# A change to a kernel

A Trainium2 kernel in Tile. Each change is traced through the code before it is run; then its result is given, and at the end why.

## The inputs

From the reference program:

~~~python
D_MODEL = 1024
BATCH = 1
SEQ = 512
DEPTH = 2
N_META = 16
DN_HEADS = 4
DN_DK = 128
DN_DV = 128
DN_KEY = DN_HEADS * DN_DK
DN_VAL = DN_HEADS * DN_DV
CONV_W = 4
CHUNK = 64
SA_HEADS = 8
SA_DH = 64
SA_W = SA_HEADS * SA_DH
IDX_HEADS = 8
IDX_DH = 64
K_MAX = 256
Q_BLOCK = 128
ROPE_THETA = 10000.0
MIX_W = DN_VAL + SA_W
N_GROUPS = 4
EXP_PER_GROUP = 8
N_EXPERTS = N_GROUPS * EXP_PER_GROUP
TOP_K_IN_GROUP = 2
D_EXPERT = 256
DEEPNORM_ALPHA = (2.0 * DEPTH) ** 0.25
DEEPNORM_BETA = (8.0 * DEPTH) ** -0.25
SPLIT_SIZES = (DN_KEY, DN_KEY, DN_VAL, DN_VAL, DN_HEADS, DN_HEADS,
               SA_W, SA_W, SA_W, IDX_HEADS * IDX_DH, IDX_DH, IDX_HEADS)
SPLIT_POINTS = tuple(int(s) for s in np.cumsum(SPLIT_SIZES)[:-1])
D_IN_PROJ = int(sum(SPLIT_SIZES))
VALUE_COLS = (2, 8)
kernel_name = 'hybrid_deltanet_dsa_hmoe'
F32 = jnp.float32
_drawn_inputs = setup_inputs
def setup_inputs(seed: int = 0) -> dict:
    key = jax.random.key(seed)
    ks = jax.random.split(key, 20)
    nrm = lambda k, shape, s: jax.random.normal(k, shape, F32) * s
    d_sc = D_MODEL ** -0.5
    col_scale = np.concatenate([np.full((s,), DEEPNORM_BETA if i in VALUE_COLS else 1.0, np.float32)
                                for i, s in enumerate(SPLIT_SIZES)])
    dt = jnp.exp(jax.random.uniform(ks[5], (DEPTH, DN_HEADS), F32, math.log(1e-3), math.log(1e-1)))
    return {
        'x': nrm(ks[0], (BATCH, SEQ, D_MODEL), 1.0),
        'meta_tokens': nrm(ks[1], (N_META, D_MODEL), 1.0),
        'w_in': nrm(ks[2], (DEPTH, D_MODEL, D_IN_PROJ), d_sc) * jnp.asarray(col_scale),
        'conv_w': nrm(ks[3], (DEPTH, CONV_W, 2 * DN_KEY + DN_VAL), CONV_W ** -0.5),
        'a_log': jnp.log(jax.random.uniform(ks[4], (DEPTH, DN_HEADS), F32, 1.0, 16.0)),
        'dt_bias': dt + jnp.log(-jnp.expm1(-dt)),
        'dn_norm_g': 1.0 + nrm(ks[6], (DEPTH, DN_DV), 0.02),
        'w_out': nrm(ks[7], (DEPTH, MIX_W, D_MODEL), MIX_W ** -0.5 * DEEPNORM_BETA),
        'ln1_g': 1.0 + nrm(ks[8], (DEPTH, D_MODEL), 0.02),
        'ln1_b': nrm(ks[9], (DEPTH, D_MODEL), 0.02),
        'w_grp': nrm(ks[10], (DEPTH, D_MODEL, N_GROUPS), d_sc),
        'b_grp': nrm(ks[11], (DEPTH, N_GROUPS), 0.01),
        'w_rtr': nrm(ks[12], (DEPTH, D_MODEL, N_EXPERTS), d_sc),
        'b_rtr': nrm(ks[13], (DEPTH, N_EXPERTS), 0.01),
        'w1': nrm(ks[14], (DEPTH, N_EXPERTS, D_MODEL, D_EXPERT), d_sc),
        'w3': nrm(ks[15], (DEPTH, N_EXPERTS, D_MODEL, D_EXPERT), d_sc),
        'w2': nrm(ks[16], (DEPTH, N_EXPERTS, D_EXPERT, D_MODEL), D_EXPERT ** -0.5 * DEEPNORM_BETA),
        'ln2_g': 1.0 + nrm(ks[17], (DEPTH, D_MODEL), 0.02),
        'ln2_b': nrm(ks[18], (DEPTH, D_MODEL), 0.02),
    }
def setup_inputs(seed=0):
    import zlib
    import numpy as np
    out = dict(_drawn_inputs(seed))
    spreads = {}
    factors = {'dn_norm_g': 8.0, 'b_grp': 5.812, 'b_rtr': 6.286}
    for name, (base, spread) in spreads.items():
        noise = np.random.default_rng([zlib.crc32(name.encode()), seed]).standard_normal(out[name].shape)
        drawn = base * np.exp(spread * noise) if base else spread * noise
        out[name] = __import__('jax').numpy.asarray(drawn.astype(out[name].dtype))
    for name, factor in factors.items():
        out[name] = (out[name] * factor).astype(out[name].dtype)
    return out
~~~

## The kernel

This version passes the check below. Parts that the changes do not touch are left out, as marked.

~~~python
import contextlib
import itertools
import math
from contextlib import ExitStack
import concourse.bass as bass
import concourse.tile as tile
from concourse import mybir
from concourse.bass import ds
from concourse._compat import with_exitstack
F32 = mybir.dt.float32
F32R = mybir.dt.float32r
BF = mybir.dt.bfloat16
I32 = mybir.dt.int32
AF = mybir.ActivationFunctionType
OP = mybir.AluOpType
# ... lines 16 to 18 left out
P = 128
T = 528
NT = 5
OFF = [0, 16, 144, 272, 400]
CNT = [16, 128, 128, 128, 128]
D = 1024
KT = 8
HALF = 264
DEPTH = 2
MISC = 116
ALPHA = (2.0 * DEPTH) ** 0.25
TKB = 1536.0
NEG = -1e30
GONE = -3e38
# ... lines 33 to 39 stand in the diff
C_TK = C_TOK + 5
C_REV = C_TK + 20
C_ST = C_REV + 32
C_TH = C_ST + 128
N_CST = C_TH + 8
def _mm(nc, out, lhsT, rhs, start=True, stop=True):
    return nc.tensor.matmul(out, lhsT=lhsT, rhs=rhs, start=start, stop=stop)
@with_exitstack
def trunk(ctx, tc, a, out, dbg=None, depth=DEPTH, stop=None):
# ... lines 49 to 55 left out
    wpool = ctx.enter_context(tc.tile_pool(name="weights", bufs=3))
    tpool = ctx.enter_context(tc.tile_pool(name="temps", bufs=8))
    mpool = ctx.enter_context(tc.tile_pool(name="mats", bufs=2))
    spool = ctx.enter_context(tc.tile_pool(name="small", bufs=2))
# ... lines 60 to 64 left out
    def unit(name, dt=F32):
        return upool.tile([P, 4 * T], dt, name=name, tag="u")
    def temp(name, tag="t"):
        return tpool.tile([P, T + 3], F32, name=name, tag=tag, bufs={"t": 5, "r": 2}[tag])
# ... lines 69 to 75 left out
    def warm(n):
        p = po_("warm")
        for _ in range(n):
# ... lines 79 to 83 left out
    def rotary():
        ru = unit("ru")
# ... lines 86 to 88 left out
    def residual():
        hu = [unit(f"hu{j}") for j in range(2)]
        return [h0] + [hu[(t - 1) // 2][:, (t - 1) % 2 * D:(t - 1) % 2 * D + D] for t in range(1, NT)], hu
    def fetch(h, src, tiles=range(1, NT)):
# ... lines 93 to 113 left out
    def bcast(src, l, n, name, pool=spool):
# ... lines 115 to 117 left out
    def row_bcast(t):
        for j in range(2):
            c = slice(512 * j, 512 * j + 512)
            p = pa("lnp")
            _mm(nc, p, ones[0:1], t[0:1, c])
            nc.scalar.copy(t[:, c], p)
    def row_quarters(dst, norm, l):
        for q in range(4):
            src = a["lnq"][l, norm, q:q + 1]
            nc.sync.dma_start(dst[32 * q:32 * q + 32, 0:D // 2],
                              bass.AP(tensor=src.tensor, offset=src.offset, ap=[[0, 32], [1, D // 2]]))
    def rpow(dst, src, expo, w, n=P):
        return nc.gpsimd.tensor_tensor(dst, src, expo[:n, :w], op=OP.pow)
    def transposed(t, emit):
        n = CNT[t]
        for j in range(2):
            p = (pa, pb)[j]("tp")
            for k in range(4):
                ins = nc.tensor.transpose(p[:, k * P:k * P + n], h[t][:n, (4 * j + k) * P:(4 * j + k + 1) * P],
                                          ident[:n, :n])
            emit(j, p.rearrange("p (k c) -> p k c", k=4)[:, :, :n])
        return ins
    def split(hi, lo, src, lo_engine):
        return nc.scalar.copy(hi, src), lo_engine.tensor_tensor(lo, src, hi, op=OP.subtract)
    def transposed_h(tiles, hh, hl):
        last = []
        for t in tiles:
            def emit(j, p, t=t):
                sl = (slice(None), slice(None), slice(OFF[t], OFF[t] + CNT[t]))
                hi = hh[j].rearrange("p (k c) -> p k c", k=4)[sl]
                lo = hl[j].rearrange("p (k c) -> p k c", k=4)[sl]
                last[:] = split(hi, lo, p, nc.vector)
            last.insert(0, transposed(t, emit))
        return last
    def transposed_meta(hh, hl):
        p = pa("tpm")
        for c in range(2):
            ins = nc.tensor.transpose(p[:, c * P:(c + 1) * P], mq[:, c * P:(c + 1) * P], ident)
        src = p[:, 0:2 * P].rearrange("p (c q r) -> p q c r", c=2, q=4)
        for j in range(2):
            hi, lo = (x[j].rearrange("p (q c t) -> p q c t", q=2, c=2)[:, :, :, 0:16] for x in (hh, hl))
            last = split(hi, lo, src[:, 2 * j:2 * j + 2, :, 0:16], nc.vector)
        return [ins, *last]
    def split_units():
        return [[unit(f"h{w}{j}", F32R) for j in range(2)] for w in "hl"]
    def weights(l, ct, m=P, src="w_in", extra=None):
        raw = wpool.tile([P, D], F32, name="wr", tag="wl", bufs=4)[:, :KT * m]
        nc.sync.dma_start(raw, a[src][l, ct][:, :KT * m])
        if extra is not None:
# ... lines 167 to 173 stand in the diff
        nc.sync.dma_start(gw, a["w_r"][l])
        lcol = spool.tile([P, 2, KT], F32, name="lcol")
        nc.sync.dma_start(lcol, a["ln1_c"][l])
        ng = spool.tile([P, 1], F32, name="ng")
        nc.sync.dma_start(ng, a["ng"][l])
        return gw, lcol, ng, bcast(a["alog"], l, 4, "alog"), bcast(a["dtb"], l, 4, "dtb"), bcast(a["b_r"], l, 36, "br")
    def scaled_router(dst, gw, lcol):
        nc.gpsimd.tensor_tensor(dst, gw, lcol[:, 0, :, None].to_broadcast([P, KT, 36]), op=OP.mult)
    def channel_sums(gw, lcol):
        part = spool.tile([P, 2, 36], F32, name="part", bufs=1)
        nc.vector.tensor_scalar(part[:, 1, :], gw[:, 0, :], lcol[:, 1, 0:1], None, op0=OP.mult)
        for k in range(1, KT):
# ... lines 186 to 191 left out
    def behind_marks():
        stack = contextlib.ExitStack()
        for ins in marks:
            stack.enter_context(tc.issue_after(ins.ins))
# ... lines 196 to 206 left out
    held = [None, None]
    for l in range(depth):
# ... lines 209 to 215 left out
        tiles_q = range(NT) if l + 1 < DEPTH else range(1, NT)
        q0 = OFF[tiles_q[0]]
        rows = T - q0
# ... lines 219 to 221 left out
        def clear_rows(i):
            if i == 0:
                cleared[:] = [unit("zr")[:, 0:zw // 2]]
# ... lines 225 to 228 left out
        cw = spool.tile([P, 48], F32, name="cw", bufs=1)
        nc.sync.dma_start(cw, a["conv"][l])
        wts, loaded = {}, []
        def load_part(pair, j, queue=nc.sync):
            w = unit(f"we{j}")
            src = (a["w13"][l, j] if j < 4 else a["w2"][l, j - 4])[2 * pair:2 * pair + 2]
            loaded[:] = [queue.dma_start(w[:, 0:2048].rearrange("p (e c) -> p e c", e=2), src.rearrange("e p c -> p e c"))]
            wts.setdefault(pair, []).append([w[:, 1024 * c:1024 * c + 1024] for c in range(2)])
# ... lines 237 to 239 left out
        def project(ct, evac, m=P, src="w_in", x=(hh, hl), c0=0, between=None, w=None):
            hi, lo = w or weights(l, ct, m, src)
            w = (T - c0) // 2
            for half in range(2):
                p = pa("pj")[:m, :w]
                cols = slice(c0 + half * w, c0 + (half + 1) * w)
                for wt, i in ((hi, 0), (hi, 1), (lo, 0)):
                    for k in range(KT):
                        xs = slice((k % 4) * T + cols.start, (k % 4) * T + cols.stop)
                        _mm(nc, p, wt[:, k * m:(k + 1) * m], x[i][k // 4][:, xs], start=(wt is hi and i == 0 and k == 0),
                            stop=(wt is lo and k == KT - 1))
                evac(cols, p)
                if half == 0 and between:
                    between()
        def project_to(ct, dst, scale=1.0, m=P, **kw):
            def evac(cols, p):
                nc.scalar.activation(dst[:m, cols], p, AF.Copy, scale=scale)
            project(ct, evac, m, **kw)
        def apply_rope(dst, raw, eng, m=P, c0=0):
            sw = temp("sw")
            for b in range(0, m, 64):
                nc.sync.dma_start(sw[b:b + 32, c0:T], raw[b + 32:b + 64, c0:T])
                nc.sync.dma_start(sw[b + 32:b + 64, c0:T], raw[b:b + 32, c0:T])
            d = dst[:m, c0:]
            nc.gpsimd.tensor_tensor(sw[:m, c0:T], sw[:m, c0:T], rope[:m, 1, c0:], op=OP.mult)
            eng.tensor_tensor(d, raw[:m, c0:T], rope[:m, 0, c0:], op=OP.mult)
            eng.tensor_tensor(d, d, sw[:m, c0:T], op=OP.add)
# ... lines 267 to 270 left out
        kx = unit("kx", F32R)
# ... lines 272 to 279 left out
        sm = spool.tile([P, NT, MISC - 64], F32, name="sm", bufs=1)
# ... lines 281 to 296 left out
        at = sm[:, :, 12:16].rearrange("p t h -> p h t")
        G = 4 * NT
# ... lines 299 to 303 left out
        nc.scalar.activation(beta, bt, AF.Tanh, scale=0.5)
        nc.vector.tensor_scalar(beta, beta, 0.5, 0.5, op0=OP.mult, op1=OP.add)
        xa = gate("xa")
        nc.vector.tensor_tensor(xa, at, hb(dtb), op=OP.add)
        ea = gate("ea")
        nc.scalar.activation(ea, xa, AF.Abs)
        nc.scalar.activation(ea, ea, AF.Exp, scale=-1.0)
# ... lines 311 to 328 left out
        with tc.issue_after(soft.ins):
# ... lines 330 to 334 left out
        split(*gr, g, nc.vector)
        gf = g.rearrange("p h t -> p (h t)")
        p = pb("gcp")
        _mm(nc, p[:, 0:G], tri, gf)
        _mm(nc, p[:, 32:32 + G], ones, gf)
# ... lines 340 to 344 left out
        nc.vector.tensor_copy(gc.rearrange("p h t -> p (h t)"), p[:, 0:G])
        ekd = gate("ekd")
        nc.vector.tensor_tensor(ekd.rearrange("p h t -> p (h t)"), p[:, 32:32 + G], gc.rearrange("p h t -> p (h t)"),
                                op=OP.subtract)
        nc.scalar.activation(ekd, ekd, AF.Exp)
        egl = gate("egl")
        nc.scalar.activation(egl.rearrange("p h t -> p (h t)"), p[:, 32:32 + G], AF.Exp)
        egc = gate("egc")
        nc.scalar.activation(egc, gc, AF.Exp)
        scores = unit("scores")
        scratch = scores[:, 1344:]
        soff = (None, 0, 144, 416, 816)
        def stacked(dst, src):
            for c in range(2):
                s, o = slice(64 * c, 64 * c + 64), slice(64 - 64 * c, 128 - 64 * c)
                nc.scalar.copy(dst[c][s], src[s])
                nc.vector.tensor_tensor(dst[c][o], src[s], dst[c][s], op=OP.subtract)
        def index_queries(j):
            raw = temp("raw")
            project_to(28 + j, raw, 0.125, c0=16)
            apply_rope(raw[:, :T], raw, nc.vector, c0=16)
            stacked(qi, raw[:, 16:T])
        def key_tiles(w):
            return ((0, w),) if w <= 512 else ((0, HALF), (HALF, w))
        def index_scores(j):
            for t in range(1, NT):
                w, o = OFF[t] + P, OFF[t]
                sc = scores[:, soff[t]:soff[t] + w]
                for c in range(2):
# ... lines 374 to 380 left out
                    if hd == 0:
                        nc.scalar.activation(sc, r, AF.Copy, scale=wi[:, t, 0:1])
# ... lines 383 to 388 left out
        def select_keys(t):
            w, o = OFF[t] + P, OFF[t]
# ... lines 391 to 398 left out
        zt = unit("zt")
# ... lines 400 to 402 left out
        def blocks(x, n=4):
            return x.rearrange("p (t c) -> p t c", t=n)
        def heads_in(hd):
            dn = unit("dn")
            for part in (1, 0, 2):
                cin = temp("cin")
                nc.gpsimd.memset(cin[:, 0:3], 0.0)
# ... lines 410 to 416 stand in the diff
                th = cin[:, :T]
                nc.scalar.activation(th, dst, AF.Tanh)
                nc.vector.scalar_tensor_tensor(dst, th, 1.0, dst, op0=OP.add, op1=OP.mult)
            return dn
        def gate_in(hd):
            zth = temp("zth")
            zs = zt[:, hd * T:(hd + 1) * T]
            def evac_z(s, p):
                nc.scalar.activation(zth[:, s], p, AF.Tanh, scale=0.5)
                nc.scalar.activation(zs[:, s], p, AF.Copy, scale=hng)
            project(12 + hd, evac_z, c0=q0)
            nc.vector.scalar_tensor_tensor(zs[:, q0:], zth[:, q0:T], 1.0, zs[:, q0:], op0=OP.add, op1=OP.mult)
        class Head:
            pass
        def square(src, dst):
            junk = mpool.tile([P, P], F32, name="junk", bufs=1)
            nc.scalar.activation(junk[:src.shape[0]], src, AF.Square, accum_out=dst)
        def prepare(hd, dn, LT, dq):
# ... lines 435 to 437 left out
            dk = unit("dk")
# ... lines 439 to 447 left out
            for t in range(1, NT):
                nc.tensor.transpose(pk[:, (t - 1) * P:t * P], k[:, OFF[t]:OFF[t] + P], ident)
# ... lines 450 to 460 left out
            for t in range(1, NT):
                s = slice((t - 1) * P, t * P)
                nc.scalar.activation(H.kg[:, s], pk[:, s], AF.Copy, scale=egc[:, hd, t:t + 1])
# ... lines 464 to 469 left out
            for t in range(1, NT):
                s = slice((t - 1) * P, t * P)
                nc.vector.scalar_tensor_tensor(dec[:, s], p[:, s], gc[:, hd, t:t + 1], maskd,
                                               op0=OP.subtract, op1=OP.add)
# ... lines 474 to 477 left out
            for t in range(1, NT):
                ks = k[:, OFF[t]:OFF[t] + P]
                _mm(nc, p[:, (t - 1) * P:t * P], ks, ks)
            for t in range(1, NT):
                s = slice((t - 1) * P, t * P)
# ... lines 483 to 493 left out
            nc.vector.scalar_tensor_tensor(H.dec0, p[:16, 0:16], gc[:16, hd, 0:1], maskd[:16, :16],
                                           op0=OP.subtract, op1=OP.add)
# ... lines 496 to 499 left out
            nc.scalar.activation(H.kd0, p[:16, 64:192], AF.Copy, scale=Bc[:16, 2, 0:1])
            nc.scalar.activation(H.vn0, p[:16, 192:320], AF.Copy, scale=nk[:16, 0:1])
            return H
        def prepare_rest(H, nq_):
            q, k, v, rk, nk = H.q, H.k, H.v, H.rk, H.nk
            p = pc("qkp")
            for t in range(1, NT):
                _mm(nc, p[:, (t - 1) * P:t * P], k[:, OFF[t]:OFF[t] + P], q[:, OFF[t]:OFF[t] + P])
            for t in range(1, NT):
                s = slice((t - 1) * P, t * P)
# ... lines 510 to 512 left out
            for t in range(1, NT):
                nc.tensor.transpose(p[:, (t - 1) * P:t * P], v[:, OFF[t]:OFF[t] + P], ident)
# ... lines 515 to 631 left out
        def recur(Hs, full, wT, qc):
# ... lines 633 to 643 left out
            for t in range(NT):
# ... lines 645 to 659 left out
                for i, H in enumerate(Hs):
# ... lines 661 to 672 left out
                    if t in tiles_q:
                        p = pc("op")
                        if t:
                            _mm(nc, p[:, 0:P], H.qe[:, s], So, start=True, stop=False)
                            _mm(nc, p[:, 0:P], H.AT[:, s], H.vnew, start=False, stop=True)
                            dst = H.qe[:, s]
                        else:
                            _mm(nc, p[:16, 0:P], H.AT0, H.vnew[:16])
                            dst = H.o0 = H.m[:16, 320:448]
                        square(p[:n, 0:P], ss[:n, hd % 2, t:t + 1])
                        nc.scalar.copy(dst, p[:n, 0:P])
                if t in tiles_q:
# ... lines 685 to 692 left out
        def finish(Hs):
            for H in Hs:
                hd = H.hd
                p = pc("otp")
                for t in tiles_q:
                    n, o = CNT[t], OFF[t]
# ... lines 699 to 709 left out
        def delta_in(hd):
            with ExitStack() as behind:
                if l and hd == 0:
                    for i in held:
                        behind.enter_context(tc.issue_after(i.ins))
                heads[hd] = heads_in(hd)
        def delta_prepare(pair):
            lx = unit("lx")
            LT, full = lx[:, 0:8 * P], lx[:, 8 * P:16 * P]
            dq = unit("dq")
            Hs = [prepare(2 * pair + i, heads.pop(2 * pair + i), LT[:, i * C4:(i + 1) * C4], dq) for i in range(2)]
# ... lines 721 to 730 left out
        def delta_finish(pair):
            finish(pairs.pop(pair)[0])
# ... lines 733 to 738 left out
        def att_queries(j):
            if j == 0:
                att["q"] = unit("qT")
            raw = temp("raw")
            project_to(16 + j, raw, -0.125, c0=q0)
            apply_rope(att["q"][:, j * T:(j + 1) * T], raw, nc.gpsimd, c0=q0)
        def att_keys(j):
            if j == 0:
                att["k"] = [unit(f"sk{c}", F32R) for c in range(2)]
            raw = temp("raw")
            project_to(20 + j, raw)
            apply_rope(raw[:, :T], raw, nc.gpsimd)
            stacked([k_[:, j * T:(j + 1) * T] for k_ in att["k"]], raw[:, :T])
        def att_values(j):
            if j == 0:
                att["v"] = unit("vk")[:, :2048].rearrange("p (t c) -> p t c", t=4), temp("vm"), temp("vmb")
                nc.gpsimd.memset(att["v"][2], 0.0)
            vk, vm, vmb = att["v"]
            raw = temp("raw")
            project_to(24 + j, raw)
# ... lines 759 to 765 stand in the diff
        chunks = [(t, i) for t in tiles_q for i in range(2)]
        parts = []
        def halves_of_queries(ci):
            return att["qs"][:, ci % 2 * 2 * T:ci % 2 * 2 * T + 1024].rearrange("p (x j c) -> p x j c", x=4, j=2)
        def query_parts(ci):
            if ci < len(chunks):
                t, i = chunks[ci]
                n, o = CNT[t], OFF[t]
                v = halves_of_queries(ci)
                src = att["q"].rearrange("p (j c) -> p j c", j=4)[:, 2 * i:2 * i + 2, o:o + n]
                for c in range(2):
                    s = slice(64 * c, 64 * c + 64)
                    nc.gpsimd.tensor_copy(v[s, c, :, :n], src[s])
                    nc.vector.tensor_copy(v[64 - 64 * c:128 - 64 * c, c, :, :n], src[s])
                    nc.gpsimd.tensor_tensor(v[s, 2 + c, :, :n], src[s], v[s, c, :, :n], op=OP.subtract)
                parts.append(v)
        def attend(t):
            if t not in tiles_q:
                return
            sk, (vk, vm, vmb) = att["k"], att["v"]
            if t == tiles_q[0]:
# ... lines 787 to 789 left out
                att["o"], att["qs"] = unit("so"), unit("qs", F32R)
                for ci in range(2):
                    v = halves_of_queries(ci)
# ... lines 793 to 796 left out
            n, o = CNT[t], OFF[t]
# ... lines 798 to 803 left out
            for hd in range(8):
# ... lines 805 to 808 left out
                if hd % 4 == 0:
                    query_parts(2 * tiles_q.index(t) + hd // 4 + 1)
                    qs = parts.pop(0)
                c = hd % 2
                for c0, c1 in key_tiles(w):
                    s, k_ = slice(c0, c1), slice(pair * T + c0, pair * T + c1)
# ... lines 815 to 822 left out
                nc.scalar.activation(lg, lg, AF.Exp, bias=st[:n, 0:1], scale=-1.0, accum_out=sums_[:n, 0, hd:hd + 1])
                nc.vector.tensor_copy(pm[:n, hd * 16:hd * 16 + 16], lg[:, 0:16])
                if t:
                    p = pa("ptp")
                    for tk in range(1, t + 1):
                        nc.tensor.transpose(p[:, (tk - 1) * P:tk * P], lg[:, OFF[tk]:OFF[tk] + P], ident)
                    pt = temp("pt")
                    (nc.scalar.copy if hd % 4 else nc.vector.tensor_copy)(pt[:, :t * P], p[:, :t * P])
                    pts.append(pt)
                if t and hd % 2:
                    for tk in range(1, t + 1):
                        for c, pt in enumerate(pts):
                            nc.tensor.matmul(po[64 * c:64 * c + 64, pair * P:pair * P + P],
                                             lhsT=vk[:, tk - 1, (hd - 1 + c) * 64:(hd + c) * 64], rhs=pt[:, (tk - 1) * P:tk * P],
# ... lines 837 to 858 left out
        mh = [unit(f"mh{j}", F32R) for j in range(2)]
        ml = [unit(f"ml{j}", F32R) for j in range(2)]
        for j, src in ((0, zt), (1, so)):
            for k in range(4):
                s = slice(k * T + q0, (k + 1) * T)
                split(mh[j][:, s], ml[j][:, s], src[:, s], nc.vector if k % 2 or j else nc.gpsimd)
# ... lines 865 to 901 left out
        for ct in range(KT):
            mo = mos[ct] = temp("mo")
            def evac(cols, p, mo=mo):
# ... lines 905 to 930 left out
        mv = spool.tile([P, NT, 2], F32, name="mv", bufs=1)
# ... lines 932 to 995 left out
        key, above = rt(32), rt(32)
# ... lines 997 to 999 left out
        nc.vector.scalar_tensor_tensor(key, above, 64.0, key, op0=OP.mult, op1=OP.add)
# ... lines 1001 to 1044 left out
        tki = spool.tile([P, 16], F32, name="tki", bufs=1)
# ... lines 1046 to 1057 left out
        def gather(pair):
            xe = wpool.tile([P, D], F32, name="xe", tag="wl", bufs=4)
            nc.gpsimd.memset(xe, 0.0)
            ins = nc.gpsimd.indirect_dma_start(
                out=xe[:, :], out_offset=None, in_=hs[:, :],
                in_offset=bass.IndirectOffsetOnAxis(ap=gix[:, pair:pair + 1], axis=0),
                bounds_check=T - q0 - 1, oob_is_err=False)
            return xe, ins
        xes = []
        for pair in range(2):
            xe, gathered = gather(pair)
            xes.append(xe)
        with tc.issue_after(gathered.ins):
            load_part(2, 3, nc.gpsimd)
        with tc.issue_after(listed.ins):
            ge = rt(4)
            nc.vector.tensor_tensor(ge, gl, over(gm, 4), op=OP.subtract)
# ... lines 1075 to 1077 left out
            nc.vector.tensor_tensor(e2, m8[:, :, 1], m8[:, :, 0], op=OP.subtract)
# ... lines 1079 to 1085 left out
        def gate_table():
            gb = spool.tile([P, 3, 2, NT], BF, name="gb", bufs=1)
            rest = spool.tile([P, 2, NT], F32, name="grest", bufs=1)
            for j in range(3):
                src = rest if j else gates
                nc.vector.tensor_copy(gb[:, j, :, :nq], src[:, :, :nq])
                if j < 2:
                    nc.vector.tensor_tensor(rest[:, :, :nq], src[:, :, :nq], gb[:, j, :, :nq], op=OP.subtract)
# ... lines 1094 to 1107 left out
            nc.vector.scalar_tensor_tensor(dest, p[:, 48:64], float(rows), tki, op0=OP.mult, op1=OP.add)
# ... lines 1109 to 1111 left out
        with tc.issue_after(listed.ins):
# ... lines 1113 to 1122 left out
        def expert_hidden(xT, ws):
# ... lines 1124 to 1126 left out
            for k in range(KT):
                for c in cs:
                    fed = _mm(nc, p1[64 * c:64 * c + 64], xT[:, k, 64 * c:64 * c + 64],
                              ws[k // 2][c][:, k % 2 * 512:k % 2 * 512 + 512], start=(k == 0), stop=(k == KT - 1))
            hid = mpool.tile([P, 2 * P], F32, name="hid", tag="vnew")[:n]
            nc.scalar.activation(hid, p1[:n, 0:2 * P], AF.Tanh, scale=0.5)
            nc.vector.scalar_tensor_tensor(hid, hid, 1.0, p1[:n, 0:2 * P], op0=OP.add, op1=OP.mult)
            nc.vector.scalar_tensor_tensor(hid, hid, 0.5, p1[:n, 2 * P:4 * P], op0=OP.mult, op1=OP.mult)
            return hid, fed
        def expert_out(hid, ws):
# ... lines 1137 to 1142 left out
            nc.scalar.copy(hidT[:, 0:2 * n], p2[:, 0:2 * n])
            p3 = [bank("yp2") for bank in (po_, pa)]
            for j in range(2):
                for f in range(2):
                    for c in cs:
                        fed = _mm(nc, p3[j][64 * c:64 * c + 64], hidT[:, f * n + 64 * c:f * n + 64 * c + 64],
                                  ws[j][c][:, 512 * f:512 * f + 512], start=(f == 0), stop=(f == 1))
            return p3, fed
        def gated(p3, gate, yh, yl, n=P):
            for j in range(2):
                p = p3[j][:n]
                done = nc.scalar.activation(yh[j][:n], p, AF.Copy, scale=gate[:n])
                nc.vector.scalar_tensor_tensor(yl[j][:n], p, gate[:n], yh[j][:n], op0=OP.mult, op1=OP.subtract)
            return done
        def gated_rows(p3, gate, y):
            done = nc.scalar.activation(y[:, 0:512], p3[0], AF.Copy, scale=gate)
            nc.vector.tensor_scalar(y[:, 512:D], p3[1], gate, None, op0=OP.mult)
            return done
        def slots(toks, tag="r"):
            G = tpool.tile([P, T + 3], F32R, name="G", tag=tag, bufs=2)
            nc.gpsimd.tensor_scalar(G[:, 0:T - q0], tid[:, 0:T - q0], toks, None, op0=OP.is_equal)
            return G
        def halves(name, tag):
            return [tpool.tile([P, T + 3], F32R, name=name, tag=tag, bufs=5)[:, 0:512] for j in range(2)]
        def transpose_rows(xe, xT):
            for j in range(2):
                p = pb("xtq")
                for k in range(4):
                    nc.tensor.transpose(p[:, k * P:(k + 1) * P], xe[:, (4 * j + k) * P:(4 * j + k + 1) * P], ident)
                for k in range(4):
                    kk, src = 4 * j + k, p[:, k * P:(k + 1) * P]
                    g_, b_ = lcol[:, 0, kk:kk + 1], lcol[:, 1, kk:kk + 1]
                    if k % 4 == 3:
                        last = nc.vector.tensor_scalar(xT[:, kk, :], src, g_, b_, op0=OP.mult, op1=OP.add)
# ... lines 1177 to 1208 stand in the diff
            for t in tiles:
                x, g_, b_ = (mq, lnq[:, 0:D // 4], lnq[:, D // 4:D // 2]) if t == 0 else (h[t], *rowed["gb"])
                nc.vector.scalar_tensor_tensor(x, x, ALPHA, g_, op0=OP.mult, op1=OP.mult)
                nc.vector.scalar_tensor_tensor(x, b_, ALPHA, x, op0=OP.mult, op1=OP.add)
        def fetch_rows():
            for t in norder:
                o = OFF[t] - q0
                if t:
                    merged[t] = unit(f"yr{t}")
                    for i in range(2):
                        nc.sync.dma_start(merged[t][:, i * D:(i + 1) * D], ytab[i * rows + o:i * rows + o + P, :])
                else:
                    merged[t] = lnwq[:, 6 * D // 4:2 * D]
                    for i in range(2):
                        for q in range(4):
                            nc.sync.dma_start(merged[t][32 * q:32 * q + 16, i * D // 4:(i + 1) * D // 4],
                                                ytab[i * rows:i * rows + 16, q * D // 4:(q + 1) * D // 4])
        def merge_rows(t):
            x, w = (h[t], D) if t else (mq, D // 4)
            for i in range(2):
                nc.vector.tensor_tensor(x, x, merged[t][:, i * w:(i + 1) * w], op=OP.add)
        for pair in range(16):
            if pair == 8 and l + 1 < depth:
                with tc.issue_after(loaded[0].ins):
                    begun = begin(l + 1)
            if pair == 2:
                lnu = unit("lnu")
                rowed["gb"] = [lnu[:, i * D:(i + 1) * D] for i in range(2)]
                for r, nm in zip(rowed["gb"], ("_g", "_b")):
                    nc.sync.dma_start(r[0:1], a["ln1" + nm][l:l + 1])
            xe = xes.pop(0)
            xT = wpool.tile([P, KT, P], F32, name="xT", tag="wl", bufs=4)
# ... lines 1241 to 1262 stand in the diff
            if pair == 4:
                with tc.issue_after(fed.ins):
                    for r in rowed["gb"]:
# ... lines 1266 to 1273 stand in the diff
                done = gated_rows(p3, gate, yw)
                nc.gpsimd.indirect_dma_start(
# ... lines 1276 to 1290 stand in the diff
        ttab = dpool.tile([1024 + P, 1], I32, name=f"ttab{l}")
        wtab = dpool.tile([1024 + P, 1], F32, name=f"wtab{l}")
        etab = dpool.tile([16, 64], I32, name=f"etab{l}")
        with tc.If(n_extra > 0):
            ov = unit("ov")
            area[:] = [ov[:, 0:T], 0]
            none = spool.tile([P, 9], I32, name="none", bufs=1)
# ... lines 1298 to 1304 left out
            ci = 0
            for s in (1, 2, 4, 8, 16):
                nc.vector.tensor_copy(cum[1 - ci][:, :s], cum[ci][:, :s])
                nc.vector.tensor_tensor(cum[1 - ci][:, s:32], cum[ci][:, s:32], cum[ci][:, :32 - s], op=OP.add)
                ci = 1 - ci
            sb = cum[1 - ci][:, :32]
            blk = ov[:, 3 * T:3 * T + 512].rearrange("p (a b) -> p a b", a=16)
            nc.vector.tensor_tensor(blk, cum[ci][:, None, :32].to_broadcast([P, 16, 32]),
# ... lines 1313 to 1319 left out
            nc.vector.tensor_tensor(sb, cum[ci][:, :32], nb, op=OP.subtract)
            toki = spool.tile([P, NT], I32, name="toki", bufs=1)
            nc.vector.tensor_scalar(toki, cst[:, C_TOK:C_TOK + NT], -float(q0), None, op0=OP.add)
            for i in range(2):
                tmp, first, slot, low = rt(32), rt(), rt(), rt()
                nc.vector.tensor_tensor(tmp, O[i], sb[:, None, :].to_broadcast([P, nq, 32]), op=OP.mult)
                nc.vector.tensor_reduce(first, tmp, axis=AX.X, op=OP.add)
                nc.vector.scalar_tensor_tensor(slot, first, 64.0, rank[:, i, :nq], op0=OP.mult, op1=OP.add)
# ... lines 1328 to 1331 left out
                for t in tiles_q:
# ... lines 1333 to 1337 left out
            with tc.For_i(0, n_extra, 1) as b:
# ... lines 1339 to 1346 left out
                tf = spool.tile([P, 1], F32, name="tf", bufs=1)
                nc.vector.tensor_copy(tf, ti)
                gi = spool.tile([P, 1], I32, name="gi", bufs=1)
                nc.vector.tensor_copy(gi, tf)
                xe = wpool.tile([P, D], F32, name="xeo", tag="wl", bufs=4)
                nc.gpsimd.memset(xe, 0.0)
                nc.gpsimd.indirect_dma_start(
                    out=xe[:, :], out_offset=None, in_=hs[:, :],
                    in_offset=bass.IndirectOffsetOnAxis(ap=gi[:, 0:1], axis=0),
                    bounds_check=T - q0 - 1, oob_is_err=False)
                xT = wpool.tile([P, KT, P], F32, name="xTo", tag="wl", bufs=4)
                transpose_rows(xe, xT)
                w = [unit(f"wo{j}")[:, 0:2048] for j in range(3)]
                for j in range(3):
                    src = a["w13"][l, 2 * j:2 * j + 2, ds(e, 1)] if j < 2 else a["w2"][l, :, ds(e, 1)]
                    nc.sync.dma_start(w[j].rearrange("p (j o c) -> p j o c", j=2, o=1), src.rearrange("j o p c -> p j o c"))
                wo = [[x[:, 1024 * j:1024 * j + 1024]] for x in w for j in range(2)]
                p3 = expert_out(expert_hidden(xT, wo[:4])[0], wo[4:])[0]
                yw = unit("ywo", F32R)
                yh = [yw[:, 0:512], yw[:, 512:D]]
                yl = halves("ylo", "t")
                gated(p3, gt, yh, yl, 64)
# ... lines 1369 to 1375 stand in the diff
            nxt = split_units()
            tables = rotary()
            spill = dpool.tile([512, D], F32, name=f"spill{l}")
        modes = {}
        def block(t):
            if t == 0:
                return mq, lnwq[:, 0:D // 4], lnwq[:, D // 4:D // 2], lnwq[:, D:5 * D // 4]
            return h[t], lnw[:, 0:D], lnw[:, D:2 * D], merged[t][:, 0:D]
        def norm_stats(t, evac, mode):
            modes[t] = mode
# ... lines 1386 to 1394 stand in the diff
                    _mm(nc, p[32 * q:32 * q + 32, 0:1], fold, parts)
                return p[:, 0:1]
            if t:
                nc.vector.tensor_scalar(mv[:, t, 0:1], sums[:, t, 0:1], sums[:, t, 1:2], -1.0 / D, op0=OP.add, op1=OP.mult)
            else:
                nc.vector.tensor_scalar(mv[:, t, 0:1], total(sums[:, 0, 0:1]), -1.0 / D, None, op0=OP.mult)
            held[0] = nc.scalar.activation(junk[:, 0:D if t else D // 4], x, AF.Square, bias=mv[:, t, 0:1], accum_out=ssq[:, c])
# ... lines 1402 to 1404 left out
            if mode == "f":
                nc.vector.scalar_tensor_tensor(sc, x, mv[:, t, 0:1], g_, op0=OP.add, op1=OP.mult)
            else:
                nc.vector.tensor_tensor(nmr[:, c], mv[:, t, 0:1], rs[:, c], op=OP.mult)
        def norm(t):
            o, c = OFF[t], slice(t, t + 1)
            x, g_, b_, sc = block(t)
            if modes[t] == "f":
                nc.vector.scalar_tensor_tensor(x, sc, rs[:, c], b_, op0=OP.mult, op1=OP.add)
            else:
                if modes[t][0] == "a":
                    nc.scalar.activation(sc, x, AF.Identity, bias=nmr[:, c], scale=rs[:, c])
# ... lines 1417 to 1419 left out
                engines[0].tensor_tensor(sc, sc, g_, op=OP.mult)
                engines[1].tensor_tensor(x, sc, b_, op=OP.add)
            if l == DEPTH - 1:
# ... lines 1423 to 1436 left out
        if "h2" in dbg and l == depth - 1:
            for t in tiles_q:
                if t:
                    nc.sync.dma_start(dbg["h2"][OFF[t]:OFF[t] + CNT[t]], h[t][:CNT[t]])
# ... lines 1441 to 1443 left out
def _consts():
# ... lines 1445 to 1455 left out
    for t in range(NT):
        c[:, C_TOK + t] = OFF[t] + i
    c[:, C_ST:C_ST + P] = i[:, None] < i[None, :]
    c[:, C_TH:C_TH + 8] = 64 * np.arange(1, 9)
    for l in range(DEPTH):
        tok = np.maximum(c[:, C_TOK:C_TOK + NT] - (16 if l + 1 == DEPTH else 0), 0)
# ... lines 1462 to 1468 left out
    cos, sin = np.cos(ang).T, np.sin(ang).T.copy()
# ... lines 1470 to 1473 left out
def pack(x, meta_tokens, w_in, conv_w, a_log, dt_bias, dn_norm_g, w_out, ln1_g, ln1_b,
# ... lines 1475 to 1482 left out
    main = main.reshape(2, KT, P, 32, P).transpose(0, 3, 2, 1, 4).reshape(2, 32, P, D)
    rest = np.concatenate([col[n] for n in ("ik", "iw", "db", "da")] + [w_grp, w_rtr], 2)
    rest = rest.reshape(2, KT, P, MISC).transpose(0, 2, 1, 3).reshape(2, 1, P, KT * MISC)
    rest = np.concatenate([rest, np.zeros((2, 1, P, D - KT * MISC), np.float32)], 3)
    w13 = np.stack([w1.reshape(2, 32, 4, 2, P, 256), w3.reshape(2, 32, 4, 2, P, 256)], 5)
    return {
# ... lines 1489 to 1492 left out
        "w_out": ac(w_out.reshape(2, KT, P, KT, P).transpose(0, 3, 2, 1, 4).reshape(2, KT, P, D)),
# ... lines 1494 to 1516 left out
~~~

## The check

Each version is built for the chip and then run in the instruction-level simulator with its race detector on. The run must end, and the outputs must be finite and agree with the reference within bounds. A version can fail by a data race, a semaphore race, a deadlock, NaN or inf, wrong values, a read of memory that it has not written, or a refusal by the build. The simulator fills memory that was never written with NaN and refuses most reads of bytes that still belong to an earlier tile. Tile gives a tile its slot at its first write; tiles of one tag take their slots in the order in which the code first writes them, while other ready work may be reordered; a deadlock over slots is found when the kernel is built.

## Change 1, to the kernel above

~~~diff
--- before.py
+++ after.py
@@ -33,7 +33,7 @@
 NORM = "s1tf s2tf s0tf n2 n1 n0 s3epvp t1 n3 s4tf t0 t2 n4"
 NORM_LAST = "s1tapp n1 s3ef s2tf n2 s4ef n3 n4"
 ORDER = ("X0 H1 H0 P0 C0 I0 X1 H2 C1 X2 X3 C2 R0 Z0 C3 H3 q0 S1 Z1 q1 S2 P1 q2 S3 k0 q3 k1 Z3 k2 I1 k3 E0 Z2 v0 R1 v1 v2 v3 A0 S4 A1 A2 E1 A3 A4").split()
-SENT = 12
+SENT = 14
 C_ID, C_TRI, C_MD, C_MC, C_M16, C_EO = 0, 128, 256, 384, 512, 544
 C_IOTA = C_EO + 2
 C_TOK = C_IOTA + 64
@@ -167,7 +167,11 @@
             scaled_router(raw.rearrange("p (k m) -> p k m", k=KT)[:, :, m - 36:], *extra)
         hi = wpool.tile([P, D], F32R, name="wh", tag="wh", bufs=2)
         lo = wpool.tile([P, D], F32R, name="wl", tag="wl", bufs=4)
-        split(hi[:, :KT * m], lo[:, :KT * m], raw, nc.vector if src == "w_out" and ct % 2 else nc.gpsimd)
+        nc.scalar.copy(hi[:, :KT * m], raw)
+        eng, n = (nc.vector, 1) if src == "w_out" and ct % 2 else (nc.gpsimd, 4)
+        for i in range(n):
+            c = slice(i * KT * m // n, (i + 1) * KT * m // n)
+            eng.tensor_tensor(lo[:, c], raw[:, c], hi[:, c], op=OP.subtract)
         return hi, lo
     def begin(l):
         gw = spool.tile([P, KT, 36], F32, name="gw", bufs=1)
@@ -410,7 +414,7 @@
                 project_to(part * 4 + hd, cin[:, 3:], 0.5)
                 dst = dn[:, part * T:(part + 1) * T]
                 ci = (part * 4 + hd) * 4
-                nc.gpsimd.tensor_scalar(dst, cin[:, 0:T], cw[:, ci:ci + 1], None, op0=OP.mult)
+                nc.scalar.activation(dst, cin[:, 0:T], AF.Copy, scale=cw[:, ci:ci + 1])
                 for j in range(1, 4):
                     nc.vector.scalar_tensor_tensor(dst, cin[:, j:j + T], cw[:, ci + j:ci + j + 1], dst,
                                                    op0=OP.mult, op1=OP.add)
@@ -759,7 +763,7 @@
             p = pb("vtp")
             for t in range(1, NT):
                 nc.tensor.transpose(p[:, (t - 1) * P:t * P], raw[:, OFF[t]:OFF[t] + P], ident)
-            nc.vector.tensor_copy(vk[:, :, j * P:(j + 1) * P], p.rearrange("p (t c) -> p t c", t=4))
+            nc.scalar.copy(vk[:, :, j * P:(j + 1) * P], p.rearrange("p (t c) -> p t c", t=4))
             p = pb("vtm")
             nc.tensor.transpose(p[:16, :P], raw[:, 0:16], ident)
             nc.scalar.copy(vm[:16, j * P:(j + 1) * P], p[:16, :P])
@@ -1177,32 +1181,34 @@
                     else:
                         nc.scalar.activation(xT[:, kk, :], src, AF.Identity, bias=b_, scale=g_)
             return last
-        def combine(t, j, G, yh, yl, last=None):
+        def combine(t, j, sets, last=None):
             p = pc("cmb")
+            first = True
             if t:
                 x = h[t][:, j * 512:(j + 1) * 512]
-                g_ = G[:, OFF[t] - q0:OFF[t] - q0 + P]
                 if last == "e":
                     _mm(nc, p, ident, x, start=True, stop=False)
-                _mm(nc, p, g_, yh[j], start=last != "e", stop=False)
-                _mm(nc, p, g_, yl[j], start=False, stop=True)
+                    first = False
+                for G, yh, yl in sets:
+                    for y in (yh, yl):
+                        _mm(nc, p, G[:, OFF[t] - q0:OFF[t] - q0 + P], y[j], start=first, stop=(G is sets[-1][0] and y is yl))
+                        first = False
             else:
                 x, p = mq, p[:, 0:D // 4]
-                for y in (yh, yl):
-                    for q in range(4):
-                        _mm(nc, p[32 * q:32 * q + 32], G[:, 0:32].bitcast(F32),
-                            y[q // 2][:, q % 2 * 256:q % 2 * 256 + 256].bitcast(F32), start=(y is yh), stop=(y is yl))
+                for G, yh, yl in sets:
+                    for y in (yh, yl):
+                        for q in range(4):
+                            _mm(nc, p[32 * q:32 * q + 32], G[:, 0:32].bitcast(F32),
+                                y[q // 2][:, q % 2 * 256:q % 2 * 256 + 256].bitcast(F32), start=first,
+                                stop=(G is sets[-1][0] and y is yl))
+                        first = False
             if last == "e":
                 nc.scalar.activation(x, p, AF.Copy, accum_out=sums[:, t, j:j + 1])
             elif last:
                 nc.vector.tensor_tensor_reduce(x, x, p, 1.0, 0.0, OP.add, OP.add, sums[:, t, j:j + 1])
             else:
                 nc.vector.tensor_tensor(x, x, p, op=OP.add)
-        todo = []
-        def advance(k):
-            for _ in range(min(k, len(todo))):
-                combine(*todo.pop(0))
-        rowed, merged = {}, {}
+        rowed, merged, late = {}, {}, []
         norm_steps = (NORM_LAST if l + 1 == DEPTH else NORM).split()
         norder = [int(x[1]) for x in norm_steps if x[0] == "s"]
         def rescale(tiles):
@@ -1241,22 +1247,24 @@
             transpose_rows(xe, xT)
             if pair < 14:
                 xes.append(gather(pair + 2)[0])
-            yw = wpool.tile([P, D], F32 if pair < SENT else F32R, name="yw", tag="wh", bufs=2)
+            yw = (wpool.tile([P, D], F32, name="yw", tag="wh", bufs=2) if pair < SENT else unit("yw", F32R))
             load_pair(pair)
             if pair == 15:
                 lnw = unit("lnw")
                 if 0 in tiles_q:
                     lnwq = unit("lnwq")
+                    nc.gpsimd.memset(lnwq[:, 6 * D // 4:2 * D], 0.0)
+                fetch_rows()
+                if 0 in tiles_q:
                     row_quarters(lnwq, 1, l)
-                    nc.gpsimd.memset(lnwq[:, 6 * D // 4:2 * D], 0.0)
                 for i, nm in enumerate(("_g", "_b")):
                     src = a["ln2" + nm]
                     nc.sync.dma_start(lnw[:, i * D:(i + 1) * D],
                                       bass.AP(tensor=src.tensor, offset=src.offset + l * D, ap=[[0, P], [1, D]]))
-                fetch_rows()
+                with tc.issue_after(fed.ins):
+                    for t in norder[:2]:
+                        merge_rows(t)
             ws = wts.pop(pair)
-            if pair == 15 and l + 1 == DEPTH:
-                advance(10)
             hid, fed = expert_hidden(xT, ws[:4])
             if pair == 0:
                 gate_table()
@@ -1266,8 +1274,10 @@
                         row_bcast(r)
             if pair in (5, 6):
                 rescale(torder[:3] if pair == 5 else torder[3:])
-            with tc.issue_after(fed.ins):
-                advance(5)
+            if pair == 15:
+                with tc.issue_after(fed.ins):
+                    for t in norder[2:]:
+                        merge_rows(t)
             p3, fed = expert_out(hid, ws[4:])
             gate = gtab[:, pair:pair + 1]
             if pair < SENT:
@@ -1276,15 +1286,9 @@
                     out=ytab[:, :], out_offset=bass.IndirectOffsetOnAxis(ap=dest[:, pair:pair + 1], axis=0),
                     in_=yw[:, :], in_offset=None, bounds_check=2 * rows - 1, oob_is_err=False)
                 continue
-            yh = [yw[:, 0:512], yw[:, 512:D]]
-            yl = halves("yl", "t")
+            yh, yl = ([yw[:, i + 512 * j:i + 512 * j + 512] for j in range(2)] for i in (0, D))
             done = gated(p3, gate, yh, yl)
-            with tc.issue_after(fed.ins):
-                advance(10)
-            G = slots(tki[:, pair:pair + 1])
-            last_pair = (G, yh, yl)
-            if pair < 15:
-                todo += [(t, j, G, yh, yl) for t in tiles_q for j in range(2 if t else 1)]
+            late.append((slots(tki[:, pair:pair + 1]), yh, yl))
         if l + 1 < depth:
             with tc.issue_after(done.ins):
                 begun += (weights(l + 1, 32, MISC, extra=begun[:2]),)
@@ -1369,7 +1373,7 @@
                 G = slots(tf)
                 for t in torder:
                     for j in range(2 if t else 1):
-                        combine(t, j, G[:64], [x[:64] for x in yh], [x[:64] for x in yl])
+                        combine(t, j, [(G[:64], [x[:64] for x in yh], [x[:64] for x in yl])])
         sums = spool.tile([P, NT, 2], F32, name="sums", bufs=1)
         ssq = spool.tile([P, NT], F32, name="ssq", bufs=1)
         if l + 1 < depth:
@@ -1386,9 +1390,8 @@
             c = slice(t, t + 1)
             x, g_, b_, sc = block(t)
             junk = merged[t][:, D:2 * D] if t else merged[t]
-            merge_rows(t)
             for j in range(2 if t else 1):
-                combine(t, j, *last_pair, evac)
+                combine(t, j, late, evac)
             def total(parts):
                 p = pb("fold")
                 for q in range(4):
~~~

### Trace

1. Hunks in order.
 - `SENT = 14`: pairs 0..13 scatter to `ytab`, pairs 14 and 15 take the slot-matrix path (before: 12..15).
 - `weights`: the low half is formed in 1 or 4 column pieces; tags `wh`, `wl`.
 - `heads_in`: first conv tap moves from gpsimd to scalar.
 - `att_values`: PSUM `vtp` evacuated by scalar into `vk`.
 - `combine`: takes a list `sets`; `todo`/`advance` removed; `late` added.
 - Pair loop: `yw` for late pairs becomes `unit("yw", F32R)`; `fetch_rows` and the `merge_rows` calls move into pair 15; `G` tiles (tag "r") and `yw` views collect in `late`.
 - Overflow `combine` call takes a one-element list.
 - `norm_stats`: no merge, `combine(t, j, late, evac)`.

2. `weights`. For m=128, `KT * m` is 1024, so n=4 gives pieces 0:256, 256:512, 512:768, 768:1024. For MISC=116 the width is 928, pieces of 232, last end 928. With n=1 the slice is 0:KT*m. `raw` was already sliced to `KT * m`. The pieces cover everything read by `wt[:, k * m:(k + 1) * m]`. The scalar copy writes `hi` first and Tile orders the subtract after it. Closed.

3. Conv tap. `nc.scalar.activation(dst, cin[:, 0:T], AF.Copy, scale=cw[:, ci:ci + 1])`: the scale is a [P,1] SBUF operand, which the Trainium skill's ScalarE page allows as a per-partition pointer. `cin[:, 0:3]` is zeroed by the memset and `cin[:, 3:]` is filled by `project_to`, so every byte read is written. Value: cin times weight, as before. Closed.

4. `vk` evacuation. `p` is a PSUM bank of 512 fp32 viewed as (4,128); scalar reads PSUM legally and writes SBUF fp32. Four transposes fill it. The next `p = pb("vtm")` is another tile. Closed.

5. `combine` flags. With t nonzero, mode "e": the identity matmul has start True, then `first=False`. Sets (G14, yh14, yl14), (G15, yh15, yl15): matmuls yh14, yl14, yh15 with stop False, yl15 with `G is sets[-1][0]` True and `y is yl` True. With another mode the first yh14 has start True. One group per bank. With t=0: `first` stays True over the four q of yh14; they go to four different 32-partition quadrants, so each `start` clears only its own quadrant; afterwards False. Stop falls on all four q of yl15. In the overflow call the same `G[:64]` object is in the tuple and in `sets[-1][0]`, so the identity test holds. Closed.

6. `yw` shape. `unit` is [P, 2112] F32R; slices start at i + 512*j for i in (0, 1024): 0:512, 512:1024, 1024:1536, 1536:2048. `gated` writes all four. `G` columns `OFF[t] - q0` up to T - q0 are written by `slots`. Closed on content. How many slots `upool` has is in a left-out line, so the two added units held to the norm cannot be totalled.

7. Early merge. In pair 15 `fetch_rows()` reads `ytab` after the scatter of pair 13 in program order; the scatters of pairs 0..13 are all traced earlier, and Tile tracks the DRAM access. `merged[t]` for t=0 is memset over 1536:2048 before the partial-row DMAs, so `merge_rows(0)` reads initialised bytes. `rescale` runs at pairs 5 and 6, before any merge, so ALPHA scales only the residual. `fed` at pair 15 before `expert_hidden` is pair 14's, so it exists. Addition order changes only rounding. Each t in `norder` is merged once: `norder[:2]` then `norder[2:]`. The call inside `norm_stats` is gone, so nothing doubles. Closed.

8. `G` tiles, tag "r". The allocation is `tpool.tile([P, T + 3], F32R, name="G", tag=tag, bufs=2)` with default `tag="r"`; `slots(tki[:, pair:pair + 1])` is called for pairs 14 and 15 and both are stored: `late.append((slots(...), yh, yl))`. Their only readers are `combine(t, j, late, evac)` in `norm_stats`, which comes after the pair loop and after the `with tc.If(n_extra > 0)` block. Thus from pair 15 to the norm both slots of "r" are occupied. Does anything ask for tag "r" in between? Yes: inside the overflow loop stands `G = slots(tf)`, again with the default tag, followed by `combine(t, j, [(G[:64], ...)])`.

9. Slot count by hand in the new version.
 - Pair 14: G14 written, slot A.
 - Pair 15: G15 written, slot B.
 - Overflow loop body: Gov is a third tile, and its first write `nc.gpsimd.tensor_scalar(G[:, 0:T - q0], ...)` needs A or B.
 - A is released only after every access of G14. The last is the `combine` for the final t of `norm_steps`, in the norm phase.
 - B likewise with G15.
 Can those combines run before the overflow block? They read and write `h[t]` (`x = h[t][:, j * 512:(j + 1) * 512]`, then `tensor_tensor_reduce` or the scalar copy into `x`). The overflow combine ends in `nc.vector.tensor_tensor(x, x, p, op=OP.add)` on the same `h[t]`. So the norm combine has a read-after-write dependency on the overflow block and is behind it. In the other direction the overflow block waits for a slot that the norm combine frees. That is a cycle.

10. Does a runtime-false `If` avoid it? No: the block is scheduled as a unit when the kernel is built, and slots are assigned there whatever `n_extra` turns out to be. The block is traced for each layer.

11. Count against the version before. There `todo` received pairs 12, 13 and 14 and was drained by `advance(5)` and `advance(10)`; at most 9 entries per pair. Within pair 15 the two advances could clear all of pair 14's. Only `last_pair`'s G survived to the norm, in one slot, and Gov took the other: 2 of 2. Now two survive plus Gov is 3 of 2. The count agrees with `bufs=2` before and not after.

12. Other tags across the block. `halves("ylo", "t")` takes two of five "t" slots; the late pairs no longer use "t", so this got easier. `xeo` and `xTo` use "wl" as before. `yw` left "wh", freeing it. `ov`, three `wo` and `ywo` units now stand beside two held `yw` units; the pool size is unseen, and a shortage would be the same kind of failure.

13. Weighing. Operands, flags, coverage and the merge move all close. The cycle over tag "r" is certain on every schedule, because tag "r" has two slots and both holders' last reads depend on the block that needs the third. The build is expected to find this as a deadlock over slots before anything is simulated.

Verdict before the run: it deadlocks (chance of passing: 4 in 100).

### Result

The version deadlocked.

~~~text
DeadlockException: Deadlock detected!
Tile mv_13132 (needed by I-13135, InstMemset from kernel.py::938) is waiting for a slot of tag 'mv' (without tag= or offset=, a tile's tag is its name) of pool 'small' (bufs=1); all of that tag's slots are held by mv_5759.
Tile sm_7846 (needed by I-7847, InstMemset from kernel.py::285) is waiting for a slot of tag 'sm' (without tag= or offset=, a tile's tag is its name) of pool 'small' (bufs=1); all of that tag's slots are held by kept_5803.
Tile G_7537 (needed by I-7339, BassTileConditionalBlock from kernel.py::1298) is waiting for a slot of tag 'r' of pool 'temps' (bufs=2); all of that tag's slots are held by G_7211, G_7324.
If the tiles on a line above must be live at the same time, raise bufs= for their tag or give some of them another tag.
  line 1516, in kernel: with tile.TileContext(nc, schedule_with_timeline_sim=True) as tc:
~~~

## Trying a fix

Steps 8 and 9 found this fault. G_7211 and G_7324 are the matrices kept in `late`, and G_7537 is that of `slots(tf)` under the conditional block at 1298: three tiles for `bufs=2` of tag 'r'. The overflow needs another tag with a free slot; "t" has five.

~~~diff
--- before.py
+++ after.py
@@ -1164,5 +1164,5 @@
             return done
         def slots(toks, tag="r"):
-            G = tpool.tile([P, T + 3], F32R, name="G", tag=tag, bufs=2)
+            G = tpool.tile([P, T + 3], F32R, name="G", tag=tag, bufs={"t": 5, "r": 2}[tag])
             nc.gpsimd.tensor_scalar(G[:, 0:T - q0], tid[:, 0:T - q0], toks, None, op0=OP.is_equal)
             return G
@@ -1371,5 +1371,5 @@
                 yl = halves("ylo", "t")
                 gated(p3, gt, yh, yl, 64)
-                G = slots(tf)
+                G = slots(tf, "t")
                 for t in torder:
                     for j in range(2 if t else 1):
~~~

The overflow matrix now takes one "t" slot beside the two of `ylo` and the one of `tid`, four of five, while the late pairs hold none there. Both "r" slots can then stay held until the norm, and no tile grows. The open risk is the unit pool, whose size is left out: two late `yw` units live across `ov`, three `wo` and `ywo`. The message names no unit, but this block may have been stopped before such a shortage showed. Chance of passing: 77 in 100.

The patched version passed the check.

The run confirms that the overflow `G` fits beside the two `ylo` tiles in "t", and that the forecast's worry over the left-out unit pool does not come true for this check; the patched version was not run on a chip. The patch cures the fault for the check. It drops no part of the change and gives up one spare "t" slot inside the overflow block.

## Why change 1 failed

The rule is that a slot is freed only after every access to its tile, so readers that must follow a block cannot free slots for it. That tiles of one tag share `bufs` slots shows in the message; the release rule is how Tile releases tiles, and the message does not state it. Before the change, `advance` drained all but `last_pair`, so one "r" slot was free for the overflow block. The 'mv' and 'sm' lines are likely downstream of the stuck block.

On a chip. The build stops while the instructions are being ordered, so no program exists and nothing reaches a chip.

The trace in hindsight. Steps 8 and 9 decided it and hold.

Step 1 is false in "`fetch_rows` and the `merge_rows` calls move into pair 15" as far as `fetch_rows` goes: that call already stood under `if pair == 15:` and only moves up within it, while `merge_rows` does move there from `norm_stats`.

Step 11 holds, though it leaves out a third call in pair 15, the `advance(10)` before `expert_hidden`, present only when `l + 1 == DEPTH`; the conclusion of one held "r" slot does not need it.

Steps 6 and 12 left the size of `upool` open; the patched version, with the same units, passes and settles that doubt. Step 10 rested on the builder scheduling the conditional block as a unit, which the message bears out.

To carry over. When a change keeps tiles of a tag alive past a conditional block, count the tiles of that tag allocated inside the block as well, and check whether the late readers depend on that block's results.
